# A change to a kernel

A Trainium2 kernel in raw Bass. Each change is traced through the code before it is run; then its result is given, and at the end why.

## The inputs

From the reference program:

~~~python
D_MODEL = 1024
BATCH = 1
SEQ = 512
DEPTH = 1
GRID_W = 64
N_HEADS = 8
HEAD_DIM = 64
ATTN_WIDTH = N_HEADS * HEAD_DIM
CONV_WIDTH = D_MODEL // 2
CONV_K = 3
WIN_ROWS_MAX = 8
WIN_COLS = 16
Q_COL_BLOCK = 16
KEY_COL_SPAN = 32
D_FF = 4 * D_MODEL
EPS = 1e-6
NEG_INF = -1e30
PROJ_SPLITS = [ATTN_WIDTH, ATTN_WIDTH, ATTN_WIDTH, CONV_WIDTH, CONV_WIDTH, CONV_WIDTH, D_MODEL]
PROJ_WIDTH = 3 * ATTN_WIDTH + 3 * CONV_WIDTH + 2 * D_MODEL
DEPTH_2 = 2
N_A_LAYERS = DEPTH_2 // 2
N_B_LAYERS = DEPTH_2 - N_A_LAYERS
D_FF_2 = 2816
RMS_EPS = 1e-6
RWKV_HEAD = 64
RWKV_HEADS = D_MODEL // RWKV_HEAD
DECAY_LORA = 64
AAA_LORA = 64
GATE_LORA = 128
GN_EPS = 64e-5
ATT_HEAD = 64
Q_HEADS = D_MODEL // ATT_HEAD
KV_HEADS = 4
GROUP = Q_HEADS // KV_HEADS
WINDOW = 128
BLOCK = 128
KV_WIDTH = KV_HEADS * ATT_HEAD
MASK_VALUE = -1e30
_drawn_inputs = setup_inputs
def setup_inputs(seed=0):
    out = dict(first_inputs(seed))
    for name, value in second_inputs(seed + 1).items():
        if name != "x":
            out[name + "_2"] = value
    return out
def setup_inputs(seed=0):
    import zlib
    import numpy as np
    out = dict(_drawn_inputs(seed))
    spreads = {}
    factors = {'q_norm_g': 8.0,
     'k_norm_g': 8.0,
     'rwkv_w1_2': 8.0,
     'rwkv_w2_2': 8.0,
     'rwkv_gn_b_2': 3.492,
     'attn_b_q_2': 8.0}
    for name, (base, spread) in spreads.items():
        noise = np.random.default_rng([zlib.crc32(name.encode()), seed]).standard_normal(out[name].shape)
        drawn = base * np.exp(spread * noise) if base else spread * noise
        out[name] = __import__('jax').numpy.asarray(drawn.astype(out[name].dtype))
    for name, factor in factors.items():
        out[name] = (out[name] * factor).astype(out[name].dtype)
    return out
~~~

## The kernel

This version passes the check below. Parts that the changes do not touch are left out, as marked.

~~~python
from contextlib import ExitStack
import numpy as np
from concourse import mybir
from concourse.alu_op_type import AluOpType as ALU
F32 = mybir.dt.float32
F32R = mybir.dt.float32r
ACT = mybir.ActivationFunctionType
AX_X = mybir.AxisListType.X
P = 128
T = 512
D = 1024
NT = D // P
# ... lines 13 to 48 left out
for _name, _k in [("ident", 128), ("ones", 128), ("blk64", 128), ("blk1", 128), ("sel", 128), ("mean", 1),
                  ("strict", 64), ("incl", 64), ("eye", 64), ("cen", 64), ("firstT", 64), ("first", 64),
                  ("lev0", 64), ("lev1", 64), ("lev2", 64), ("lev3", 64), ("lev4", 64), ("sinks", 16)]:
    CST[_name] = _c0
    _c0 += _k
NCST = _c0
def constants():
    c = np.zeros((P, NCST), np.float32)
    i = np.arange(P)
    c[:, CST["ident"]:CST["ident"] + 128] = np.eye(P)
# ... lines 59 to 71 left out
    c[:, CST["first"]:CST["first"] + 64] = -((r % 2 == 1) & (k == r - 1)).astype(np.float32)
    for n, s in enumerate((2, 4, 8, 16, 32)):
        c[:, CST[f"lev{n}"]:CST[f"lev{n}"] + 64] = -(((r // s) % 2 == 1) & (k // s == r // s - 1)).astype(np.float32)
    return c
def spread_rows():
    return (np.arange(16)[:, None] == np.arange(1024)[None, :] // 64).astype(np.float32)
def scan_restart():
    return np.broadcast_to((np.arange(T) % CH != 0).astype(np.float32), (P, T)).copy()
NA_CLASS = (0, 1, 1, 2)
NA_KEY0 = (0, 8, 24, 32)
def na_tables():
    r, cc = np.divmod(np.arange(P), 16)
    kr, kc = np.divmod(np.arange(256), 32)
    mask = np.zeros((P, 3, 256), np.float32)
    rel_r = kr[None, :] - r[:, None] + 7
    rel_c = np.zeros((P, 3, 256), np.int64)
    for n, j in enumerate((0, 1, 3)):
        q = 16 * j + cc
        key = NA_KEY0[j] + kc
        start = np.clip(q - 8, 0, 48)
        ok = (key[None, :] >= start[:, None]) & (key[None, :] < start[:, None] + 16)
        mask[:, n, :] = np.where(ok, 0, MASKED)
        rel_c[:, n, :] = np.clip(key[None, :] - q[:, None] + 15, 0, 30)
    return mask, rel_r, rel_c
def swa_masks():
    q, s = np.arange(P)[:, None], np.arange(256)[None, :]
    ok = (s - 128 <= q) & (s > q)
    table = np.zeros((P, 2, 257), np.float32)
    table[:, :, 0:256] = np.stack([np.where(ok & (s >= 128), 0, MASKED), np.where(ok, 0, MASKED)], 1)
    return table
def build(nc, x_in, stream, vec_in, cst_in, spread_in, restart_in, bias_in, mask_in, swa_in,
          x_out):
    ctx = ExitStack()
    with ctx:
        def sb(name, shape, dt=F32):
            return ctx.enter_context(nc.sbuf_tensor(name, shape, dt))
        def sem(name):
            return ctx.enter_context(nc.semaphore(name))
        w_raw = sb("w_raw", [P, 2, SLAB])
        w_hi = sb("w_hi", [P, 2, SLAB], F32R)
        w_lo = sb("w_lo", [P, 2, SLAB], F32R)
        x = sb("x_res", [P, NT, T])
        ybuf = sb("ybuf", [P, NT, T + 2])
        work = sb("work", [P, 24, T])
        work_r = nc.alloc_sbuf_tensor_at("work_r", [P, 24, T], F32R, offset=nc.sbuf_base - 24 * T * 4)
        scratch = sb("scratch", [P, 4, T])
        vecs = sb("vecs", [P, NVEC])
        cst = sb("cst", [P, NCST])
        gains8 = sb("gains8", [P, 1])
        b_q8 = sb("b_q8", [P, 8])
        omu = sb("omu", [P, 48])
        oma = sb("oma", [P, 8])
        small = sb("small", [P, 32])
        spare = sb("spare", [P, 2])
        area = sb("area", [P, 32, T])
        base = nc.sbuf_base - 32 * T * 4
        act_hi = nc.alloc_sbuf_tensor_at("act_hi", [P, NT, T], F32R, offset=base)
        act_lo = nc.alloc_sbuf_tensor_at("act_lo", [P, NT, T], F32R, offset=base + 8 * T * 4)
        hid_hi = nc.alloc_sbuf_tensor_at("hid_hi", [P, NT, T], F32R, offset=base + 16 * T * 4)
        hid_lo = nc.alloc_sbuf_tensor_at("hid_lo", [P, NT, T], F32R, offset=base + 24 * T * 4)
        ps = ctx.enter_context(nc.psum_tensor("ps", [P, 8, 512], F32))
        spill = nc.dram_tensor("spill", [8, P, NT, T], F32).ap()
        R_, K_, V_, LW_, A_, G_, Y_, BON_ = range(8)
        S = {n: sem(n) for n in (
            "vecs_loaded", "consts_loaded", "x_loaded", "x2_loaded", "bias_loaded", "spread_loaded", "swa_loaded", "out_stored",
            "raw0_loaded", "raw1_loaded", "hi_made", "lo_made", "slab_mm", "banks0_free", "banks1_free",
            "half_mm", "half_out", "half_sq", "hi_half", "sq_made", "sq_added", "sum_mm", "mean_made", "root_made", "diag_made", "rstd_mm", "gdiag_made", "grstd_mm",
            "u_made", "uhi_made", "ulo_made", "uhi2_made", "ulo2_made", "t_scaled", "x_made", "x_end", "x_beside", "spare_set",
            "gate_scaled", "gate_made", "prod_made", "hid_hi_made", "sig_made", "tile_made", "merged_hi", "merged_made", "branch_made", "conv_done",
            "qk_sq", "qk_sum", "qk_mean", "qk_root", "qk_recip", "qk_bcast", "qk_done",
            "at_s", "at_added", "at_max", "at_exp", "at_recip", "at_p", "at_pt", "at_ptsb", "at_vblk", "at_vt", "at_vtok", "at_o", "at_osb", "vtok_mm", "vtok_out",
            "t_made", "mix_made", "mix_hi", "mix_lo", "lora_mm", "lora_lo", "lora_out", "lora_g_out", "spilled",
            "v_spilled", "lw_loaded", "a_loaded", "r_loaded", "k_loaded", "v_loaded", "kk_sq", "kk_sum", "kk_max", "kk_root", "kk_recip",
            "cum_made", "kkc_made", "at_made", "grown_made", "inv_made", "rkw_made", "rk_made", "prep_done",
            "job_mm", "dve_jobs", "act_jobs", "pe_waited",
            "g_loaded", "g7_loaded", "gn_sq", "gn_root", "gn_affine", "gn_recip", "gn_gated", "gn_hi", "gn_lo",
        )}
        raw_loaded = (S["raw0_loaded"], S["raw1_loaded"])
        banks_free = (S["banks0_free"], S["banks1_free"])
        def c(name, a=0, n=None, p0=0, p1=P):
            n = n if n is not None else {"ident": 128, "ones": 128, "blk64": 128, "blk1": 128, "sel": 16}.get(name, 64)
            return cst[p0:p1, CST[name] + a:CST[name] + a + n]
        def vec(name, k=0):
            return vecs[:, VEC[name] + k:VEC[name] + k + 1]
        def pairs(t):
            return t[:, :, 0:T].rearrange("p (a b) t -> p a b t", b=2)
        def banks(a, n=2):
            return ps[:, a:a + n, :]
        yflat = ybuf[:].rearrange("p k t -> p (k t)")
        def qk_squares(j):
            return area[:, (16 if j < 4 else 20) + j, :]
        spread, rows16, restart = yflat[:, 0:1024], yflat[0:16, 1024:1536], yflat[:, 1536:2048]
        rows16b = scratch[0:16, 2, :]
        MIX = (1, 4, 5, 0, 2, 3)
        def u_now(k):
            return ybuf[:, k, 1:T + 1]
        sinks = cst[:, NCST - 16:NCST]
        p_buf = yflat[:, 0:2056].rearrange("p (b h k) -> p b h k", b=4, h=2)
        pt_buf = yflat[:, 2056:3080].rearrange("p (b h a k) -> p b h a k", b=2, h=2, a=2)
        swa_mask = work[:, 18:20, :].rearrange("p k t -> p (k t)")[:, 0:514].rearrange("p (b k) -> p b k", b=2)
        NEG_MAX, SUM, MAX, RECIP = 12, 16, 20, 24
        KEYS = (256, 257)
        def tiny(at, t, count=2):
            return small[:, at + 2 * (t % count):at + 2 * (t % count) + 2]
        vb_buf = scratch[:, 2, :].rearrange("p (b k) -> p b k", b=2)
        vt_buf = scratch[:, 3, :].rearrange("p (b a k) -> p b a k", b=2, a=2)
        NORMS = ["first", "mlp"]
        for f in range(4):
            NORMS += [f"ffn{f}_post"] if f == 2 else [f"ffn{f}_pre", f"ffn{f}_post"]
            if f == 0:
                NORMS += ["mixer0_pre", "mixer0_post"]
            if f == 1:
                NORMS += ["kv"]
            if f == 2:
                NORMS += ["mixer1_pre", "mixer1_post"]
        NORM = {n: i for i, n in enumerate(NORMS)}
        PRE = [n for n in NORMS if not n.endswith("post")]
        SPLIT_NO = {n: i for i, n in enumerate(n for n in PRE if n != "mixer0_pre")}
        POST_NO = {n: i for i, n in enumerate([n for n in NORMS if n.endswith("post")])}
        PRE_AFTER = {"mixer0_post": "ffn1_pre", "ffn1_post": "kv", "ffn2_post": "mixer1_pre", "mixer1_post": "ffn3_pre"}
        SPLIT_BY_POST = set(PRE_AFTER.values())
        def squares(name):
            return work[:, 0:8, :] if name == "first" else work[:, 12:20, :]
        WEIGHTS_EARLY = {n: i for i, n in enumerate(PRE_AFTER)}
        T_BEFORE = {}
        made = 0
        for n in POST_NO:
            T_BEFORE[n] = made
            made += NT // 2 if n in PRE_AFTER else NT
        AFTER_POST = {"ffn0_post": "lora", "mixer0_post": "ffn1_in0", "ffn1_post": "kv", "ffn2_post": "q2",
                      "mixer1_post": "ffn3_in0"}
        GAIN = {"first": "norm1_g", "mlp": "norm2_g", "kv": "kv_norm_g",
                "ffn0_pre": "norm_g0", "ffn0_post": "norm_g1", "mixer0_pre": "norm_g2", "mixer0_post": "norm_g3",
                "ffn1_pre": "norm_g4", "ffn1_post": "norm_g5", "ffn2_pre": "norm_g6", "ffn2_post": "norm_g7",
                "mixer1_pre": "norm_g8", "mixer1_post": "norm_g9", "ffn3_pre": "norm_g10", "ffn3_post": "norm_g11"}
        PAIR_STEPS = {}
        made = 0
        for cn in range(4):
            PAIR_STEPS[f"mlp{cn}"] = made
            made += 4
        for f in range(4):
# ... lines 213 to 216 left out
        SCORE_BANKS = (6, 0)
        TURN_BANKS = (4, 2)
        STEPS = (16, 32)
# ... lines 220 to 361 left out
        def _(pool):
# ... lines 363 to 373 left out
            def lo_by_halves(n, count):
# ... lines 375 to 378 left out
                pool.drain()
                pool.sem_inc(S["lo_made"], 1)
            def rwkv_pool():
                pool.wait_ge(S["v_spilled"], 64)
                for m in range(1, NT):
# ... lines 384 to 387 left out
                    pool.drain()
# ... lines 389 to 396 left out
                    tt(rw("dg", m).rearrange("p (n t) -> p n t", t=CH), c("eye").unsqueeze(1).broadcast_to([P, NCH, 64]),
# ... lines 398 to 402 left out
                    pool.drain()
# ... lines 404 to 409 left out
            def gated(m):
# ... lines 411 to 414 left out
                pool.drain()
                tt(work[:, m, :], work[:, m, :], gate(m), ALU.mult).then_inc(S["gn_gated"], 1)
            def softmax(a):
                g0, steps = 16 * a, STEPS[a]
                for t in range(steps):
                    if a == 0:
                        tile, j = divmod(t, 4)
                        if t >= 2:
                            pool.wait_ge(S["at_vt"], t - 1)
                        v = work[:, 8 + tile, :].rearrange("p (r c) -> p r c", c=64)[:, :, NA_KEY0[j]:NA_KEY0[j] + 32]
                        nc.gpsimd.tensor_copy(vb_buf[:, t % 2, :].rearrange("p (r c) -> p r c", c=32), v).then_inc(S["at_vblk"], 1)
                    pool.wait_ge(S["at_recip"], g0 + t + 1)
# ... lines 427 to 429 left out
                    inst.then_inc(S["at_p"], 1)
# ... lines 431 to 456 left out
        def _(pe):
            mm = nc.tensor.matmul
# ... lines 459 to 474 left out
            def product(s, m, k, hi, lo, end, begin=None):
# ... lines 476 to 478 left out
                mm(out, wh, hi[:, k, :], start=(k == 0) if begin is None else begin, stop=False)
                mm(out, wh, lo[:, k, :], start=False, stop=False)
                return mm(out, wl, hi[:, k, :], start=False, stop=end)
# ... lines 482 to 496 left out
            def eager_out(key, first, kt):
                def pair_made(k):
# ... lines 499 to 501 left out
                    elif k % 2 == 0:
# ... lines 503 to 506 left out
                if name == "first":
                    pe.wait_ge(S["consts_loaded"], 16)
                slab(first, 0, 1, hi, lo, early=lambda: sums(name), middle=lambda: spread_rms(name))
                if count > 2:
                    slabs(first, count, hi, lo, begin=1)
            def post_slabs(name, first, hi, lo, kt=8, eager=None, begin=0):
                for i in range(begin, 2):
                    for s in range(2):
                        if eager is not None and i + s == 0:
                            eager()
                        else:
                            slab(first, i, s, hi, lo, kt=kt, half=S["half_mm"] if i + s == 2 else None)
                pe.wait_ge(S["sq_added"], NORM[name] + 1)
                sum_of(name, 0, True, False)
                sum_of(name, 1, False, False)
                pe.wait_ge(S["sq_made"], 4 * NORM[name] + 4)
                sum_of(name, 7, False, True).then_inc(S["sum_mm"], 1)
                stay_warm(1)
                spread_rms(name)
                stay_warm(4)
            def stay_warm(n, bank=6):
                for _ in range(n):
                    mm(ps[:, bank, :], c("ones"), cst[:, 0:512], start=True, stop=True)
            def wide_slab(first, s, hi, lo, k0):
                slab_start(first, 0, s)
                for m in range(4):
                    for k in range(4):
                        a = k * 512 + m * 128
                        wh, wl = w_hi[:, s, a:a + 128], w_lo[:, s, a:a + 128]
                        out = ps[:, 4 * s + m, :]
                        mm(out, wh, hi[:, k0 + k, :], start=(k == 0), stop=False)
                        mm(out, wh, lo[:, k0 + k, :], start=False, stop=False)
                        inst = mm(out, wl, hi[:, k0 + k, :], start=False, stop=(k == 3))
                inst.then_inc(S["slab_mm"], 1)
            def sums(name):
                pe.wait_ge(S["sq_added"], NORM[name] + 1)
                sum_of(name, 0, True, False)
                sum_of(name, 1, False, True).then_inc(S["sum_mm"], 1)
            def sum_of(name, k, start, stop):
                for t in range(4):
                    inst = mm(ps[:, 4, t:t + 1], squares(name)[:, k, 128 * t:128 * t + 128], c("mean", n=1),
                              start=(start and t == 0), stop=stop, skip_group_check=True)
                return inst
            def spread_rms(name):
                pe.wait_ge(S["diag_made"], NORM[name] + 1)
                mm(ps[:, 5, :], c("ones"), scratch[:, 2, :], start=True, stop=True).then_inc(S["rstd_mm"], 1)
            def ffn(f):
                for cn, kt in enumerate(FFN_CHUNKS):
                    key, first = f"ffn{f}_{cn}", FIRST[f"ffn{f}_in{cn}"]
                    if cn == 0 and f != 2:
                        pre_slabs(f"ffn{f}_pre", first, kt)
                    else:
                        if cn == 0:
                            eager_slab(first, act_hi, act_lo, NT, lambda k: pe.wait_ge(S["ulo2_made"], k + 1))
                            slab(first, 0, 1, act_hi, act_lo)
                        slabs(first, kt, act_hi, act_lo, begin=1 if cn == 0 else 0)
                    if cn < 2:
                        out_slabs(key, first + kt, kt)
                    else:
                        post_slabs(f"ffn{f}_post", first + kt, hid_hi, hid_lo, kt=kt,
                                   eager=lambda: eager_out(key, first + kt, kt))
            def attention(a, q_of, k_of, v_of):
                g0, steps = 16 * a, STEPS[a]
                for t in range(steps + 4):
                    if a == 1 and t == 3:
                        pe.wait_ge(banks_free[1], FIRST["o2"] // 2)
                    if t < steps:
                        if t >= 2:
# ... lines 575 to 582 stand in the diff
                        inst.then_inc(S["at_s"], 1)
                        if t < 4:
                            stay_warm(1, bank=5 if a else 4)
                    if 3 <= t <= steps + 2:
                        u = t - 3
                        if a == 0:
                            if u:
                                pe.wait_ge(S["at_vtok"], u)
                            pe.wait_ge(S["at_vblk"], u + 1)
                            for part in range(2):
                                inst = nc.tensor.transpose(ps[:, 5, 128 * part:128 * part + 128],
                                                           vb_buf[:, u % 2, 128 * part:128 * part + 128], c("ident"))
                            inst.then_inc(S["at_vt"], 1)
                        pe.wait_ge(S["at_p"], g0 + u + 1)
                        if u >= 2:
                            pe.wait_ge(S["at_ptsb"], g0 + u - 1)
                        for h in range(2):
                            for part in range(2):
                                inst = nc.tensor.transpose(ps[:, TURN_BANKS[u % 2], 256 * h + 128 * part:256 * h + 128 * part + 128],
                                                           p_buf[:, u % 4, h, 128 * part:128 * part + 128], c("ident"))
                        inst.then_inc(S["at_pt"], 1)
                    if t >= 4:
                        u = t - 4
                        pe.wait_ge(S["at_ptsb"], g0 + u + 1)
                        if a == 0:
                            pe.wait_ge(S["at_vtok"], u + 1)
                        if u:
                            pe.wait_ge(S["at_osb"], g0 + u)
                        for h in range(2):
                            for part in range(2):
                                v = vt_buf[:, u % 2, part, 64 * h:64 * h + 64] if a == 0 else v_of(u, h, part)
                                inst = mm(ps[64 * h:64 * h + 64, 3, 0:128], v, pt_buf[:, u % 2, h, part, :],
                                          start=(part == 0), stop=(part == 1))
                        inst.then_inc(S["at_o"], 1)
            def waited():
                pe.sem_inc(S["pe_waited"], 1)
            PRODUCTS = {"kT": ("K", "dg"), "bT": ("b", "dg"), "vT": ("v", None), "KKT": ("KK", None), "KabT": ("b", "KK"), "X": ("KK", "b"),
                        "KakT": ("K", "KK"), "RkT": ("K", "R"), "RbT": ("b", "R"), "Kv": ("KakT", "vT"), "W": ("XT", "KKT"), "U": ("XT", "Kv"),
                        "M": ("W", "bT"), "Q": ("W", "RbT"), "C": ("kT", "vT", "bT", "U"), "Yo": ("vT", "RkT", "U", "RbT")}
            def by_head(out, lhs, rhs, start=True, stop=True):
                for a in (0, 64):
                    b = a + 64
                    inst = mm(out[a:b], lhs[a:b], rhs[a:b], start=start, stop=stop)
                return inst
            def rwkv_job(kind, m):
                chunk = lambda tile, n: tile[:, 64 * n:64 * n + 64]
                if kind[0] == "S":
                    n = int(kind[1])
                    return by_head(ps[:, 7, 64 * (n % 2):64 * (n % 2) + 64], chunk(rw("M", m), n), state_of(n))
                if kind == "gs":
                    heads = c("blk64").rearrange("p (h k) -> p h k", h=2)[:, :, 0]
                    for t in range(4):
                        inst = mm(ps[:, 7, 128 + 2 * t:130 + 2 * t], gn_square[:, 128 * t:128 * t + 128], heads, start=True, stop=True)
                    return inst
                out = ps[:, BANK[kind, m], :]
                if kind == "spread":
                    return mm(out, spread[0:16, 128 * m:128 * m + 128], rows16, start=True, stop=True)
                if kind == "gx":
                    for t in range(4):
                        for h in range(2):
                            inst = mm(out[64 * h:64 * h + 64, 128 * t:128 * t + 128],
                                      gn_rstd[:, 2 * t + h:2 * t + h + 1].broadcast_to([P, 64]), c("ident"), start=True, stop=True)
                    return inst
                if kind == "bonus":
                    return mm(out, rk_sums, rw("rk", m), start=True, stop=True)
                for n in range(NCH):
                    half = out[:, 32 * n:32 * n + 32]
                    if kind[:2] == "LY":
                        inst = by_head(half, chunk(rw("KabT", m), n), before_turns(chunk(rw("X", m), n), int(kind[2])))
                    elif kind[:2] == "LX":
                        y = before_turns(chunk(rw("LY" + kind[2], m), n), int(kind[2]))
                        inst = by_head(half, chunk(rw("XT", m), n), y)
                    elif kind[:2] == "LT":
                        inst = by_head(half, chunk(rw("LY" + kind[2], m), n), after_turns(chunk(rw("XT", m), n), int(kind[2])))
                    elif kind == "y":
# ... lines 658 to 709 left out
            def kk_sums():
                for m in range(NT):
                    pe.wait_ge(S["kk_sq"], m + 1)
                    inst = mm(ps[0:16, 7, :], c("sel", 16 * m), work[:, m, :], start=(m == 0), stop=(m == NT - 1))
# ... lines 714 to 716 left out
            def qk_sums():
                for n, pair in enumerate((0, 2, 1, 3)):
                    pe.wait_ge(S["qk_sq"], n + 1)
                    for j in (2 * pair, 2 * pair + 1):
                        inst = mm(ps[0:16, 4, :], c("sel", 16 * j), qk_squares(j), start=(j == 0), stop=(j == 7))
                inst.then_inc(S["qk_sum"], 1)
            def qk_spread(j):
                if j >= 4:
                    pe.wait_ge(S["qk_done"], j - 3)
                mm(ps[:, 4 + j % 4, :], spread[0:16, 128 * j:128 * j + 128], rows16, start=True, stop=True).then_inc(S["qk_bcast"], 1)
# ... lines 727 to 739 left out
            pe.wait_ge(S["at_osb"], STEPS[0])
            pe.wait_ge(S["at_added"], STEPS[0])
# ... lines 742 to 746 left out
            def spread_again():
                pe.wait_ge(banks_free[1], FIRST["gates"] // 2)
                pe.wait_ge(S["gdiag_made"], 1)
                mm(ps[:, 5, :], c("ones"), scratch[:, 2, :], start=True, stop=True).then_inc(S["grstd_mm"], 1)
# ... lines 751 to 767 left out
            for j, (col, hi, lo) in enumerate(((0, act_hi, act_lo), (0, hid_hi, hid_lo), (128, act_hi, act_lo))):
                for k in range(NT):
# ... lines 770 to 772 left out
                    mm(ps[:, j, :], wh, hi[:, k, :], start=(k == 0), stop=False)
                    mm(ps[:, j, :], wh, lo[:, k, :], start=False, stop=False)
                    inst = mm(ps[:, j, :], wl, hi[:, k, :], start=False, stop=(k == NT - 1))
# ... lines 776 to 778 left out
            for j in range(24):
# ... lines 780 to 782 left out
                elif j >= 20:
# ... lines 784 to 787 left out
                mm(out, wh, hid_hi[:, kind, :], start=True, stop=False)
                mm(out, wh, hid_lo[:, kind, :], start=False, stop=False)
                inst = mm(out, wl, hid_hi[:, kind, :], start=False, stop=True)
# ... lines 791 to 820 left out
            for b in range(4):
                for a in range(2):
                    inst = nc.tensor.transpose(ps[:, 4 + b // 2, 256 * (b % 2) + 128 * a:256 * (b % 2) + 128 * a + 128],
                                               work[:, 22 + a, 128 * b:128 * b + 128], c("ident"))
            inst.then_inc(S["vtok_mm"], 1)
            pe.wait_ge(banks_free[0], FIRST["o2"] // 2)
            pe.wait_ge(S["vtok_out"], 1)
# ... lines 828 to 832 left out
        def _(act):
            af = nc.scalar.activation
            def hi_next(first, i, s):
# ... lines 836 to 838 left out
                nc.scalar.copy(w_hi[:, 1 - s, :], w_raw[:, 1 - s, :]).then_inc(S["hi_made"], 1)
# ... lines 840 to 895 left out
            def hid_half(key, i, s, pair=None):
                act.wait_ge(S["prod_made"], i + (PAIR_STEPS[key] + 1) if pair is None else i * 2 + (PAIR_STEPS[key] + s + 1))
                nc.scalar.copy(pairs(hid_hi)[:, i if pair is None else pair], banks(2 * s)).then_inc(S["hid_hi_made"], 1)
            def post_slabs(name, first, head=None, second=True):
# ... lines 900 to 912 left out
                if name in WEIGHTS_EARLY:
                    act.wait_ge(raw_loaded[1], (n // 2 + 1) * 16)
                    act.wait_ge(S["slab_mm"], n - 1)
                    nc.scalar.copy(w_hi[:, 1, 0:1024], w_raw[:, 1, 0:1024]).then_inc(S["hi_half"], 1)
                act.wait_ge(banks_free[1], first // 2 + 2)
                af(squares(name)[:, 7, :], ybuf[:, 7, 0:T], ACT.Square).then_inc(S["sq_made"], 1)
                if name in WEIGHTS_EARLY:
                    nc.scalar.copy(w_hi[:, 1, 1024:2048], w_raw[:, 1, 1024:2048]).then_inc(S["hi_made"], 1)
# ... lines 921 to 947 left out
            def attention(a):
                g0, steps = 16 * a, STEPS[a]
                for t in range(steps + 3):
                    if t < steps:
                        act.wait_ge(S["at_max"], g0 + t + 1)
                        if t >= 2:
                            act.wait_ge(S["at_recip"], g0 + t - 1)
# ... lines 955 to 957 left out
                        inst.then_inc(S["at_exp"], 1)
                    if a == 0 and 3 <= t <= steps + 2:
                        u = t - 3
                        act.wait_ge(S["at_vt"], u + 1)
                        if u >= 2:
                            act.wait_ge(S["at_o"], u - 1)
                        nc.scalar.copy(vt_buf[:, u % 2, :, :], ps[:, 5, 0:256].rearrange("p (a k) -> p a k", a=2)).then_inc(S["at_vtok"], 1)
                    if 3 <= t <= steps + 2:
                        u = t - 3
                        act.wait_ge(S["at_pt"], g0 + u + 1)
                        if u >= 2:
                            act.wait_ge(S["at_o"], g0 + u - 1)
                        nc.scalar.copy(pt_buf[:, u % 2, :, :, :],
                                       ps[:, TURN_BANKS[u % 2], :].rearrange("p (h a k) -> p h a k", h=2, a=2)).then_inc(S["at_ptsb"], 1)
            def mix(j, wait):
                dst = hid_hi if j in (1, 4) else act_hi
                for k in range(NT + 1):
# ... lines 975 to 981 left out
                    if k:
                        e = NT * j + k - 1
                        act.wait_ge(S["mix_made"], e + 1)
                        nc.scalar.copy(dst[:, k - 1, :], scratch[:, 2 + (k - 1) % 2, :]).then_inc(S["mix_hi"], 1)
            def rwkv_act():
# ... lines 987 to 996 left out
                nc.scalar.copy(work[64:128, 1, :], ps[64:128, 1, :])
# ... lines 998 to 1011 left out
                def keep(tiles):
                    def body(i, s):
                        nc.scalar.copy(pairs(tiles)[:, i * 2 + s], banks(2 * s)).then_inc(banks_free[s], 1)
# ... lines 1015 to 1027 left out
                for n in range(4):
# ... lines 1029 to 1048 left out
                    nc.scalar.copy(pairs(v_tiles)[:, n], banks(2 * s)).then_inc(banks_free[s], 1)
# ... lines 1050 to 1066 left out
            def rwkv_act_jobs():
                for kind, m in ORDER:
# ... lines 1069 to 1090 left out
                    if kind == "split":
                        act.wait_ge(S["gn_gated"], m + 1)
                        act.wait_ge(S["dve_jobs"], OUT["Q", NT - 2][1])
                        nc.scalar.copy(hid_hi[:, m, :], work[:, m, :]).then_inc(S["gn_hi"], 1)
# ... lines 1095 to 1100 left out
                    elif kind == "Yo":
                        inst = nc.scalar.copy(work[:, m, :], p)
                    else:
                        inst = nc.scalar.copy(rw(kind, m), p)
# ... lines 1105 to 1108 left out
            nc.scalar.copy(w_hi[:, 0, :], w_raw[:, 0, :]).then_inc(S["hi_made"], 1)
# ... lines 1110 to 1132 left out
            def branch(i, s, dst):
                nc.scalar.copy(dst[:, 4 * s:4 * s + 4], ps[:, 4 * s:4 * s + 4, :]).then_inc(banks_free[s], 1)
# ... lines 1135 to 1139 left out
            def gates_and_hi(i, s):
                gates(i + 2, s)
                act.wait_ge(S["tile_made"], i * 2 + (s + 1))
                nc.scalar.copy(pairs(hid_hi)[:, i * 2 + s], pairs(ybuf)[:, i * 2 + s]).then_inc(S["merged_hi"], 1)
# ... lines 1144 to 1170 left out
            act.wait_ge(S["vtok_mm"], 1)
            nc.scalar.copy(work[:, 16:18, :], ps[:, 4:6, :]).then_inc(S["vtok_out"], 1)
            attention(1)
            for k in range(NT):
                act.wait_ge(S["at_osb"], STEPS[0] + STEPS[1])
                nc.scalar.copy(act_hi[:, k, :], work[:, k, :]).then_inc(S["merged_hi"], 1)
# ... lines 1177 to 1188 left out
        def _(dve):
# ... lines 1190 to 1192 left out
            copy = nc.vector.tensor_copy
            def add_squares(name, n):
                sq = pairs(squares(name))
                dve.drain()
                dve.wait_ge(S["sq_made"], 4 * NORM[name] + n + 1)
                return tt(sq[:, 0], sq[:, 0], sq[:, n], ALU.add)
            def norm(name, factor=1.0, added=False, beside=lambda part: None):
# ... lines 1200 to 1209 left out
                dve.drain()
# ... lines 1211 to 1213 left out
            def diagonal(factor):
                for t in range(4):
                    inst = ts(scratch[:, 2, 128 * t:128 * t + 128], c("ident"), small[:, 8 + t:9 + t], factor, ALU.mult, ALU.mult)
# ... lines 1217 to 1236 left out
            def keep_rms():
                copy(scratch[:, 3, :], ps[:, 5, :])
                dve.drain()
            def post_slabs(name, first, body):
                for n in range(3):
                    dve.wait_ge(S["slab_mm"], first + n + 1)
                    body(slice(2 * n, 2 * n + 2), banks(2 * (n % 2))).then_inc(banks_free[n % 2], 1)
                    if n == 2:
                        add_squares(name, 1)
                dve.wait_ge(S["half_mm"], POST_NO[name] + 1)
                body(slice(6, 7), banks(2, 1)).then_inc(S["half_out"], 1)
                add_squares(name, 2)
                dve.drain()
                dve.wait_ge(S["half_sq"], POST_NO[name] + 1)
                sq = squares(name)
                tt(sq[:, 0, :], sq[:, 0, :], sq[:, 6, :], ALU.add).then_inc(S["sq_added"], 1)
                dve.wait_ge(S["slab_mm"], first + 4)
                body(slice(7, 8), banks(3, 1)).then_inc(banks_free[1], 1)
            def post(name, factor):
                norm(name, factor, added=True)
                for k in range(NT + 3):
                    if k >= 5 and k < NT and name not in AFTER_POST:
                        stt(out=ps[:, k - 5, :], in0=ybuf[:, k, 0:T], scalar=vec(GAIN[name], k), in1=ps[:, 5, :],
                            op0=ALU.mult, op1=ALU.mult)
                        dve.drain()
                        tt(x[:, k, :], ps[:, k - 5, :], x[:, k, :], ALU.add).then_inc(S["x_end"], 1)
                    elif k < NT and k % 2 and name in PRE_AFTER:
                        beside = ps[:, 2 + k // 2 % 2, :]
                        stt(out=beside, in0=ybuf[:, k, 0:T], scalar=vec(GAIN[name], k), in1=ps[:, 5, :], op0=ALU.mult, op1=ALU.mult)
                        dve.drain()
                        tt(x[:, k, :], beside, x[:, k, :], ALU.add).then_inc(S["x_beside"], 1)
                    elif k < NT:
                        stt(out=work[:, k, :], in0=ybuf[:, k, 0:T], scalar=vec(GAIN[name], k), in1=ps[:, 5, :],
                            op0=ALU.mult, op1=ALU.mult).then_inc(S["t_scaled"], 1)
                    if k >= 3 and name in PRE_AFTER:
                        lo_of_x(PRE_AFTER[name], k - 3)
            rms2 = scratch[:, 3, :].unsqueeze(1).broadcast_to([P, 2, T])
            def slabs(first, count, body):
                with dve.Fori(0, count // 2) as i:
                    for s in range(2):
                        dve.wait_ge(S["slab_mm"], i * 2 + (first + s + 1))
                        body(i, s)
            def scaled(dst, s):
                return tt(dst, banks(2 * s), rms2, ALU.mult)
            def add_to(acc):
                def body(i, s):
                    a = pairs(acc)[:, i * 2 + s]
                    tt(a, banks(2 * s), a, ALU.add).then_inc(banks_free[s], 1)
                return body
            def ffn(f):
                if f != 2:
                    pre(f"ffn{f}_pre")
                for cn, n in enumerate(FFN_CHUNKS):
                    first, key = FIRST[f"ffn{f}_in{cn}"], f"ffn{f}_{cn}"
                    with dve.Fori(0, n // 2) as i:
                        dve.drain()
                        dve.wait_ge(S["slab_mm"], i * 2 + (first + 1))
                        scaled(banks(0), 0).then_inc(S["gate_scaled"], 1)
                        dve.wait_ge(S["gate_made"], i + (GATE_STEPS[key] + 1))
                        scaled(work[:, 8:10, :], 0).then_inc(banks_free[0], 1)
                        dve.drain()
                        dve.wait_ge(S["slab_mm"], i * 2 + (first + 2))
                        tt(banks(2), banks(2), work[:, 8:10, :], ALU.mult).then_inc(S["prod_made"], 1)
                        dve.wait_ge(S["hid_hi_made"], i + (PAIR_STEPS[key] + 1))
                        tt(pairs(hid_lo)[:, i], banks(2), pairs(hid_hi)[:, i].bitcast(F32), ALU.subtract).then_inc(banks_free[1], 1)
                    first += n
                    if cn == 0:
                        slabs(first, 4, lambda i, s: copy(pairs(ybuf)[:, i * 2 + s], banks(2 * s)).then_inc(banks_free[s], 1))
                    elif cn == 1:
                        slabs(first, 4, add_to(ybuf))
                    else:
                        post_slabs(f"ffn{f}_post", first, lambda at, p: tt(ybuf[:, at, 0:T], p, ybuf[:, at, 0:T], ALU.add))
                post(f"ffn{f}_post", 0.5)
            def attention(a, heads_bias):
# ... lines 1311 to 1316 stand in the diff
                        for h in range(2):
                            inst = nc.vector.tensor_tensor_reduce(p_buf[:, t % 4, h, 0:KEYS[a]], ps[:, SCORE_BANKS[t % 2] + h, 0:KEYS[a]],
                                                                  heads_bias(t)[:, h, :], 1.0, 2 * MASKED, ALU.add, ALU.max,
                                                                  tiny(MAX, t)[:, h:h + 1])
                        inst.then_inc(S["at_added"], 1)
                        dve.drain()
                        if t >= 2:
                            dve.wait_ge(S["at_exp"], g0 + t - 1)
                        ts(tiny(NEG_MAX, t), tiny(MAX, t), -1.0, None, ALU.mult).then_inc(S["at_max"], 1)
                    if 1 <= t <= steps:
                        u = t - 1
                        dve.wait_ge(S["at_exp"], g0 + u + 1)
                        if u >= 4:
                            dve.wait_ge(S["at_p"], g0 + u - 3)
                        nc.vector.reciprocal(tiny(RECIP, u, 4), tiny(SUM, u)).then_inc(S["at_recip"], 1)
                    if t >= 4:
                        u = t - 4
                        tile, j = divmod(u, 4)
                        dve.wait_ge(S["at_o"], g0 + u + 1)
                        copy(work[:, tile, 128 * j:128 * j + 128], ps[:, 3, 0:128]).then_inc(S["at_osb"], 1)
            def rwkv_dve():
                dve.drain()
                ts(omu[:], vecs[:, VEC["mu0"]:VEC["mu0"] + 48], -1.0, 1.0, ALU.mult, ALU.add)
                ts(oma[:], vecs[:, VEC["k_a"]:VEC["k_a"] + 8], -1.0, 1.0, ALU.mult, ALU.add)
                norm("mixer0_pre")
                nc.vector.memset(ybuf[:, :, 0:1], 0.0)
                nc.vector.memset(work[64:128, 0, :], 0.0)
                nc.vector.memset(work[0:64, 1, :], 0.0)
                for k in range(NT):
                    stt(out=u_now(k), in0=x[:, k, :], scalar=vec(GAIN["mixer0_pre"], k), in1=ps[:, 5, :],
                        op0=ALU.mult, op1=ALU.mult).then_inc(S["u_made"], 1)
                dve.drain()
                for j in range(6):
                    hi, lo = (hid_hi, hid_lo) if j in (1, 4) else (act_hi, act_lo)
                    if j == 3:
                        dve.wait_ge(banks_free[0], FIRST["lora"] // 2 + 1)
                        copy(hid_hi[:, 0:3, :], work[:, 0:3, :])
                        dve.drain()
                        tt(hid_lo[:, 0:3, :], work[:, 0:3, :], hid_hi[:, 0:3, :].bitcast(F32), ALU.subtract).then_inc(S["lora_lo"], 1)
                        for m in range(NT):
                            if m < NT - 1:
                                dve.wait_ge(S["lora_mm"], 16 + m + 3)
                            else:
                                dve.wait_ge(S["slab_mm"], FIRST["lora"] + 2)
                            copy(work[:, 16 + m, :], ps[:, m % 4, :]).then_inc(S["lora_g_out"] if m < NT - 1 else banks_free[1], 1)
                    for k in range(NT + 1):
                        e = NT * j + k
                        if k < NT:
                            dve.wait_ge(S["t_made"], e + 1)
                            if e >= 2:
                                dve.wait_ge(S["mix_hi"], e - 1)
                                dve.wait_ge(S["mix_lo"], e - 1)
                            stt(out=scratch[:, 2 + k % 2, :], in0=ybuf[:, k, 0:T], scalar=vec(f"mu{MIX[j]}", k), in1=scratch[:, k % 2, :],
                                op0=ALU.mult, op1=ALU.add).then_inc(S["mix_made"], 1)
                        if k:
                            dve.wait_ge(S["mix_hi"], e)
                            dve.wait_ge(S["mix_made"], e)
                            tt(lo[:, k - 1, :], scratch[:, 2 + (k - 1) % 2, :], hi[:, k - 1, :].bitcast(F32), ALU.subtract).then_inc(S["mix_lo"], 1)
                dve.wait_ge(S["slab_mm"], FIRST["v"])
                nc.vector.memset(grown[:, :, 0:1], 1.0)
                dve.wait_ge(S["spilled"], 80)
                nc.vector.memset(work[:, 16:21, :], 0.0)
                dve.wait_ge(S["spread_loaded"], 48)
                scan(0)
                dve.wait_ge(S["kk_sum"], 1)
                ts(rows16, ps[0:16, 7, :], 1e-24, None, ALU.max).then_inc(S["kk_max"], 1)
                dve.wait_ge(S["kk_root"], 1)
                nc.vector.reciprocal(rows16, rows16).then_inc(S["kk_recip"], 1)
                products_0()
                rwkv_dve_jobs()
                post_slabs("mixer0_post", FIRST["rwkv_o"], lambda at, p: copy(ybuf[:, at, 0:T], p))
                post("mixer0_post", 1.0)
            def chunks(tile):
                return tile.rearrange("p (n t) -> p n t", t=CH)
            def mask(name):
                return c(name).unsqueeze(1).broadcast_to([P, NCH, 64])
# ... lines 1393 to 1397 left out
            def products_0():
# ... lines 1399 to 1402 left out
                dve.drain()
# ... lines 1404 to 1411 left out
                dve.drain()
                tt(b, kkc, in_a(0), ALU.mult)
                tt(chunks(rw("KK", 0)), chunks(kkc), grown[:, :, 0:64], ALU.mult)
                dve.drain()
                tt(b, b, cum, ALU.mult).then_inc(S["prep_done"], 1)
            def rwkv_dve_jobs():
                dve.wait_ge(S["v_spilled"], 64)
                for kind, m in ORDER[1:]:
# ... lines 1420 to 1457 left out
                    if kind == "gx":
                        w = work[:, m, :]
                        if m == NT - 1:
                            dve.drain()
                            inst = tt(w, w, p, ALU.mult)
                            dve.drain()
# ... lines 1464 to 1466 left out
                    elif kind == "spread":
                        inst = tt(kkc, kkc, p, ALU.mult)
                    elif kind == "KabT":
                        tt(chunks(rw("XT", m)), chunks(p), mask("firstT"), ALU.mult)
                        tt(chunks(rw("KabT", m)), chunks(p), mask("strict"), ALU.mult)
                        dve.drain()
                        inst = tt(chunks(rw("XT", m)), chunks(rw("XT", m)), mask("eye"), ALU.add)
                    elif kind == "X":
                        tt(chunks(rw("X", m)), chunks(p), mask("first"), ALU.mult)
                        dve.drain()
                        inst = tt(chunks(rw("X", m)), chunks(rw("X", m)), mask("eye"), ALU.add)
                    elif kind[:2] == "LY":
                        s = 2 << level
                        turns = before_turns(c(f"lev{level}"), level).unsqueeze(1).broadcast_to([P, NCH, 32 // s, s])
                        y = rw(kind, m).rearrange("p (n a b s) -> p n a b s", n=NCH, b=2, s=s)[:, :, :, 0, :]
                        inst = tt(y, p[:, 0:256].rearrange("p (n a s) -> p n a s", n=NCH, s=s), turns, ALU.mult)
                    elif kind[:2] == "LX":
                        x_even = before_turns(rw("X", m), level)
                        inst = tt(x_even, half, x_even, ALU.add)
                    elif kind[:2] == "LT":
                        x_odd = after_turns(rw("XT", m), level)
                        inst = tt(x_odd, half, x_odd, ALU.add)
                    elif kind == "M":
                        inst = tt(rw("M", m), rw("dg", m), p, ALU.subtract)
                    elif kind == "Q":
                        inst = tt(rw("Q", m), rw("R", m), p, ALU.subtract)
                    elif kind == "y":
                        dve.wait_ge(S["act_jobs"], OUT["Yo", m][1])
                        inst = tt(work[:, m, 64:T], p[:, 64:T], work[:, m, 64:T], ALU.add)
                    elif kind == "bonus":
# ... lines 1497 to 1518 left out
            tt(na_bias, na_bias, na_mask.unsqueeze(1).broadcast_to([P, 8, 768]), ALU.add)
            for s in range(2):
# ... lines 1521 to 1523 left out
                dve.drain()
                tt(z, scratch[:, 0:2, :], z, ALU.mult)
                dve.drain()
            def conv(j):
                z = ybuf[:, 4 + j, :]
                ts(area[:, 16 + j, :], z[:, 0:T], vec("conv_w", j), None, ALU.mult)
                dve.drain()
                for n in (1, 2):
                    stt(out=area[:, 16 + j, :], in0=z[:, n:n + T], scalar=vec("conv_w", 4 * n + j), in1=area[:, 16 + j, :],
                        op0=ALU.mult, op1=ALU.add)
                    dve.drain()
# ... lines 1535 to 1543 left out
            dve.drain()
            copy(hid_hi[:, 4:8, :], area[:, 16:20, :])
            dve.drain()
# ... lines 1547 to 1554 left out
            dve.drain()
# ... lines 1556 to 1559 left out
            for j in range(8):
# ... lines 1561 to 1563 left out
                if j < 4:
# ... lines 1565 to 1567 left out
                    dve.drain()
# ... lines 1569 to 1577 left out
            dve.wait_ge(S["at_osb"], STEPS[0])
            for j in range(4):
                o = work[:, j, :].rearrange("p (j r c) -> p r j c", j=4, r=8)
                copy(hid_hi[:, j, :].rearrange("p (r j c) -> p r j c", j=4, r=8), o)
            dve.drain()
# ... lines 1583 to 1591 left out
            for n, acc in enumerate((ybuf, work)):
                with dve.Fori(0, 2) as i:
                    for s in range(2):
                        dve.drain()
# ... lines 1596 to 1600 left out
                        if n == 1:
                            dve.drain()
# ... lines 1603 to 1607 left out
            for cn in range(4):
                def relu2(i, s):
                    stt(out=work[:, 8:10, :], in0=banks(2 * s), scalar=0.0, in1=rms2, op0=ALU.max, op1=ALU.mult)
                    dve.drain()
                    tt(banks(2 * s), banks(2 * s), work[:, 8:10, :], ALU.mult)
                    dve.drain()
# ... lines 1614 to 1617 left out
                    dve.drain()
# ... lines 1619 to 1624 left out
            def biased(dst, b, s):
                scaled(dst, s)
                dve.drain()
                return tt(dst, dst, b.unsqueeze(2).broadcast_to([P, 2, T]), ALU.add)
# ... lines 1629 to 1634 left out
            with dve.Fori(0, 2) as i:
                for s in range(2):
# ... lines 1637 to 1639 left out
                    dve.drain()
                    b = b_q8[:].rearrange("p (a b) -> p a b", b=2)[:, i * 2 + s]
                    tt(q, q, b.unsqueeze(2).broadcast_to([P, 2, T]), ALU.add).then_inc(banks_free[s], 1)
            dve.wait_ge(S["swa_loaded"], 16)
            attention(1, lambda t: swa_mask[:, min(t % 4, 1), :].unsqueeze(1).broadcast_to([P, 2, 257]))
# ... lines 1645 to 1647 left out
            def with_b_o(at, p):
                b = vecs[:, VEC["b_o"] + at.start:VEC["b_o"] + at.stop]
                return tt(ybuf[:, at, 0:T], p, b.unsqueeze(2).broadcast_to([P, at.stop - at.start, T]), ALU.add)
# ... lines 1651 to 1723 left out
~~~

## The check

Each version is built for the chip and then run in the instruction-level simulator with its race detector on. The run must end, and the outputs must be finite and agree with the reference within bounds. A version can fail by a data race, a semaphore race, a deadlock, NaN or inf, wrong values, a read of memory that it has not written, or a refusal by the build. The simulator fills memory that was never written with NaN and refuses most reads of bytes that still belong to an earlier tile.

## Change 1, to the kernel above

~~~diff
--- before.py
+++ after.py
@@ -575,8 +575,6 @@
                             pe.wait_ge(S["at_added"], g0 + t - 1)
                         for h in range(2):
                             out = ps[:, SCORE_BANKS[t % 2] + h, :]
-                            if a == 1 and t % 4 < 2:
-                                mm(out[:, 256:257], c("ident"), sinks[:, 2 * (t // 4) + h:2 * (t // 4) + h + 1], start=True, stop=True)
                             for part, keys in enumerate(k_of(t, h)):
                                 n = 256 // len(k_of(t, h))
                                 inst = mm(out[:, n * part:n * part + n], q_of(t, h), keys, start=True, stop=True)
@@ -1311,6 +1309,9 @@
                 g0, steps = 16 * a, STEPS[a]
                 for t in range(steps + 4):
                     if t < steps:
+                        if a == 1 and t % 4 < 2:
+                            copy(ps[:, SCORE_BANKS[t % 2]:SCORE_BANKS[t % 2] + 2, 256:257], sinks[:, 2 * (t // 4):2 * (t // 4) + 2].unsqueeze(2))
+                            dve.drain()
                         dve.wait_ge(S["at_s"], g0 + t + 1)
                         if t >= 4:
                             dve.wait_ge(S["at_pt"], g0 + t - 3)
~~~

### Trace

1. The hunks.
- Hunk 1 (PE, `attention`): removes the sink matmul `mm(out[:, 256:257], c("ident"), sinks[...], start=True, stop=True)` for `a == 1`, `t % 4 < 2`. It wrote column 256 of bank `SCORE_BANKS[t % 2] + h`. It carried no wait and no increment.
- Hunk 2 (DVE, `attention`): adds `copy(ps[:, SCORE_BANKS[t % 2]:+2, 256:257], sinks[:, 2*(t//4):+2].unsqueeze(2))` and `dve.drain()`, placed before `dve.wait_ge(S["at_s"], g0 + t + 1)`. It touches banks 6-7 (even t) and 0-1 (odd t), and `cst`.

2. Legality. The output is fp32 PSUM, shape [128, 2, 1], stepping 512 elements from bank to bank within a partition. The input is `cst[:, NCST-16:NCST]` sliced to [128, 2] and unsqueezed to [128, 2, 1]. The Trainium skill, "PSUM — Partial Sum Buffer", allows VectorE writes of 4-byte dtypes. At t = 29 the slice is `sinks[:, 14:16]`, inside 16 columns. The operands are legal.

3. Values. The identity matmul put `sinks[p, 2*(t//4)+h]` at partition p, column 256, and the copy puts the same value there. Steps with t % 4 = 2, 3 reuse what t-2 left in the same banks. The score matmuls write `out[:, 0:256]` with `start=True`, which by the same PSUM page clears bits and not data, so column 256 survives. The drain orders the copy before the DVE's own `tensor_tensor_reduce` over `0:257`. `cst` was loaded and used long before. The data is right provided nothing else touches these banks at the time.

4. Removed waits. The line `pe.wait_ge(S["at_added"], g0 + t - 1)` stays, and the `at_s` increment sits on the last score matmul. The semaphore counts are unchanged.

5. Is the copy ordered against the PE score matmuls of the same step? Here g0 = 16 and steps = 32.
- PE step t ≥ 2 waits `at_added >= 15 + t`. That count is reached by the reduce of DVE step t-2, since step u brings `at_added` to 17 + u.
- The DVE copy of step t comes after DVE step t-1 in program order and before the wait on `at_s >= 17 + t`.
- t = 4: PE waits `at_added >= 19` (reduce of step 2), then writes banks 6, 7, columns 0:256. DVE copies into banks 6, 7, column 256, after its step 3, having seen `at_s >= 20` (PE step 3) and `at_exp`. Neither implies that PE step 4 has finished.
- Conversely, PE step 4 waits on nothing the DVE raises after the copy. The next `at_added` increment, 21, is only awaited at PE step 6.
- So the two accesses have no order in either direction.

6. Does another DVE wait close it for some steps?
- t = 5: the DVE tail of step 4 waits `at_o >= 17` (u = 0). PE issues that in its trip t = 4, after the scores of step 4 and before the scores of step 5.
- The copy of step 5 into banks 0, 1 is therefore after PE trip 4, but unordered with the scores of step 5, which wait only `at_added >= 20`.
- t = 8: the tail of step 7 waits `at_o >= 20`, from PE trip 7. The scores of step 8 are not covered.
- t = 29, the last copy: the tail of step 28 waits `at_o >= 41` (PE trip 28), while PE step 29 waits `at_added >= 44` (DVE step 27). The same gap stands.
- In time, PE starts the scores of step t right after its trip t-1, about when the DVE is released by `at_o` and issues the copy, so the two fall close together.

7. First trips.
- t = 0: DVE arrives after its last q evacuation `.then_inc(banks_free[s], 1)` and `swa_loaded`, then copies into banks 6, 7.
- PE enters after `banks_free[0] >= FIRST["o2"] // 2` and `vtok_out`. `banks_free[0]` comes from the s = 0 half, before the copy, and so does not order it.
- Lines 828 to 832 are left out, and no DVE increment lies between the copy and the `at_s` wait that they could await.
- The scores of t = 0 and the copy are unordered.
- t = 1: the copy into banks 0, 1 follows `at_s >= 17` only, and PE step 1 has no wait at all.

8. Do disjoint columns save it? The copy writes column 256 and the matmuls write columns 0:256, so no byte is shared. The Trainium skill, "PSUM — Partial Sum Buffer", states that two engines on one bank and quadrant collide even at disjoint columns, that the colliding VectorE write is mostly dropped, and that guarding must be by bank and quadrant rather than by address. Both accesses span all 128 partitions of the same banks. In the original, the write sat on the PE queue ahead of the scores and was covered by `at_s`.

9. Other neighbours. `stay_warm(1, bank=5)` and the transposes use banks 5, 4, 2, and the output uses bank 3, none of them written by the copy. The earlier DVE reduce of step t-2 on these banks is followed by `dve.drain()`, which closes that read-before-write. No new wait exists, so no deadlock arises.

10. Weighing. Build, values and semaphore counts hold. The fault is the unordered DVE write against PE writes in one PSUM bank, present on every schedule for t = 0, 1, 4, 5, … 29. A pass would need the detector to compare addresses only, and the check names a bank conflict as a race. The forecast is a data race, first at t = 0 on banks 6 and 7.

Verdict before the run: it fails with a data race (chance of passing: 22 in 100).

### Result

The version failed with a data race.

~~~text
PsumBankConflict: PSUM bank conflict (core 0): PE WRITE(ps) and the earlier DVE WRITE(ps) both use PSUM bank 6, partitions 0-31, and nothing orders them: the earlier instruction is DVE instruction #1114 and engine PE is only synchronized with DVE instructions through #1111.
Prior Instruction I-20508 : DVE TensorCopy wait:S[swa_loaded]>=16 out=[dt.float32@ps_set+3328:[[4096, 128], [512, 2]]] in=[dt.float32@cst_set+1345:[[1361, 128], [1, 2]]] 
Current Instruction I-13271 :  PE Matmult wait:S[vtok_out]>=1 out=[dt.float32@ps_set+3072:[[4096, 128], [1, 128]]] in=[dt.float32@work_set+10240:[[12288, 64], [1, 128]], dt.float32@work_set:[[12288, 64], [1, 128]]] start_tensor_calc=True stop_tensor_calc=True tile_size=(64, 128) tile_position=(0, 0) 
~~~

## Trying a fix

Step 7 found it for t = 0: the message's bank 6 pair is `copy` (DVE #1114, ps+3328, column 256) against the first score matmul (ps+3072); PE knows DVE only through #1111. The copy needs the `at_s` wait before it; `at_added` then covers PE's return.

~~~diff
--- before.py
+++ after.py
@@ -1310,8 +1310,8 @@
                 for t in range(steps + 4):
                     if t < steps:
+                        dve.wait_ge(S["at_s"], g0 + t + 1)
                         if a == 1 and t % 4 < 2:
                             copy(ps[:, SCORE_BANKS[t % 2]:SCORE_BANKS[t % 2] + 2, 256:257], sinks[:, 2 * (t // 4):2 * (t // 4) + 2].unsqueeze(2))
                             dve.drain()
-                        dve.wait_ge(S["at_s"], g0 + t + 1)
                         if t >= 4:
                             dve.wait_ge(S["at_pt"], g0 + t - 3)
~~~

After `at_s >= g0 + t + 1` the scores of step t are finished. PE returns to that bank pair only at step t + 2, behind `at_added >= g0 + t + 1`, raised by the reduce that follows the copy and its drain. Columns 0:256 stay intact, and column 256 survives the next two score steps. No count changes and no wait is added. The small remaining risk is a left-out access to these banks, but the reduce already used them at the same point. Chance of passing: 94 in 100.

The patched version passed the check.

The run confirms that the patched version has no bank conflict and right values in the simulator; it was not run on a chip. The patch cures the fault: `at_s` orders the copy after the scores of its step, and `at_added` orders PE's return after the copy. The DVE copy stays, with no new semaphore. Given up is the overlap of the copy and its drain with those scores; they now stand between `at_s` and the reduce.

## Why change 1 failed

The Trainium skill, "PSUM — Partial Sum Buffer", decides the case: two engines on one bank × quadrant must be ordered, whatever the columns. Before the change the sink write was a matmul on the PE queue ahead of the scores, covered by `at_s`.

By that page a chip is harmed when the two overlap: `PSUM_COLLISION` is raised and the VectorE write is mostly dropped, so column 256 may not hold the sink (not run).

The trace in hindsight. The forecast was right. Steps 7 and 8 decided it, and both hold: the t = 0 copy is unordered with the first scores, and disjoint columns do not save it. Step 10 misreads the check: its text names a data race and not a bank conflict, and it is the result that classes the conflict as one. Step 7 rested partly on left-out lines for PE's entry waits; the message settles that. It also settles step 10's doubt: between two engines in PSUM the detector goes by bank and partitions, not by address. The closeness in time claimed in step 6 was an estimate. The gaps at t = 1, 4, 5, up to 29 were not reported one by one, since the check stopped at t = 0; the patched version closes them all through `at_s` and `at_added`.

To carry over. When a PSUM access moves to another engine, find the semaphore waits, direct or through a chain, that order it against every access by a different engine to the same bank and quadrant, both before and after it. Check the first loop trips too, where the loop may have no wait. Disjoint columns, or a `drain` on the writing engine alone, give no such order.
